# A change to a kernel

A Trainium2 kernel in raw Bass. Each change is traced through the code before it is run; then its result is given, and at the end why.

## The inputs

From the reference program:

~~~python
D_MODEL = 2048
BATCH = 1
SEQ = 256
DEPTH = 2
CHUNK = 64
N_MIXERS = 4
HEAD_DIM = 128
MIX_HEADS = D_MODEL // HEAD_DIM
DIFF_QK_DIM = HEAD_DIM // 2
Q_BLOCK = 128
N_BUCKETS = 32
BUCKET_MAX_DIST = 128
GMLP_WIDTH = D_MODEL
GMLP_BLOCK = 128
GMLP_GROUPS = MIX_HEADS
SWA_WINDOW = 128
SWA_WINDOW_CHUNKS = SWA_WINDOW // CHUNK
SWA_KV_HEADS = MIX_HEADS // 4
SSM_WIDTH = D_MODEL // 2
SSM_GROUP = 16
SSM_GROUPS = SSM_WIDTH // SSM_GROUP
SSM_STATE = 64
MEM_LEN = 256
MEM_HEADS = 4
MEM_WIDTH = MEM_HEADS * HEAD_DIM
FFN_HIDDEN = ((8 * D_MODEL // 3 + 255) // 256) * 256
A_PROJ = 2 * MIX_HEADS * 2 * DIFF_QK_DIM + MIX_HEADS * HEAD_DIM
A_OUT = MIX_HEADS * HEAD_DIM
B_PROJ = 2 * GMLP_WIDTH
B_OUT = GMLP_WIDTH
C_PROJ = (MIX_HEADS + 2 * SWA_KV_HEADS) * HEAD_DIM
C_OUT = MIX_HEADS * HEAD_DIM
D_PROJ = SSM_WIDTH
D_OUT = SSM_WIDTH
EPS = 1e-6
kernel_name = 'hybrid_chunk_causal_trunk'
~~~

The reference program's inputs, by name, type and shape:

~~~text
x: float32 [1, 256, 2048]
mem: float32 [1, 256, 2048]
rel_bias: float32 [32, 16]
norm_mix_g: float32 [2, 2048]
norm_mem_g: float32 [2, 2048]
norm_ffn_g: float32 [2, 2048]
mem_w_kv: float32 [2, 2048, 1024]
mem_q_norm_g: float32 [2, 128]
mem_k_norm_g: float32 [2, 128]
ffn_w_gate: float32 [2, 2048, 5632]
ffn_w_up: float32 [2, 2048, 5632]
ffn_w_down: float32 [2, 5632, 2048]
a_w_in: float32 [1, 2048, 6656]
a_w_out: float32 [1, 2560, 2048]
a_q_norm_g: float32 [1, 64]
a_k_norm_g: float32 [1, 64]
a_lambda_q1: float32 [1, 64]
a_lambda_k1: float32 [1, 64]
a_lambda_q2: float32 [1, 64]
a_lambda_k2: float32 [1, 64]
a_subln_g: float32 [1, 128]
b_w_in: float32 [1, 2048, 4608]
b_w_out: float32 [1, 2560, 2048]
b_ln_g: float32 [1, 2048]
b_ln_b: float32 [1, 2048]
b_w_s: float32 [1, 16, 128, 128]
b_b_s: float32 [1, 16, 128]
c_w_in: float32 [0, 2048, 3584]
c_w_out: float32 [0, 2560, 2048]
c_q_norm_g: float32 [0, 128]
c_k_norm_g: float32 [0, 128]
c_sinks: float32 [0, 16]
d_w_in: float32 [0, 2048, 1536]
d_w_out: float32 [0, 1536, 2048]
d_lambda_re: float32 [0, 64, 64]
d_lambda_im: float32 [0, 64, 64]
d_log_dt: float32 [0, 64]
d_B_re: float32 [0, 64, 64, 16]
d_B_im: float32 [0, 64, 64, 16]
d_C_re: float32 [0, 64, 16, 64]
d_C_im: float32 [0, 64, 16, 64]
d_D: float32 [0, 64, 16]
d_glu_w: float32 [0, 1024, 2048]
d_glu_b: float32 [0, 2048]
~~~

## The kernel

This version passes the check below. Parts that the changes do not touch are left out, as marked.

~~~python
# ... lines 1 to 3 stand in the diff
import concourse.bass as bass
from concourse import mybir
F32 = mybir.dt.float32
F32R = mybir.dt.float32r
ALU = mybir.AluOpType
ACT = mybir.ActivationFunctionType
AX = mybir.AxisListType
P = 128
D = 2048
SEQ = 256
TOK = SEQ // P
MEM = 256
BLOCK = 512
KT = D // P
# ... lines 18 to 21 left out
FFN = 5632
FT = FFN // P
OT = (D + MEM_HEADS * HD) // P
CHUNK_KT = 2
RING = 4
QT = D // BLOCK
HPB = BLOCK // HD
# ... lines 29 to 35 left out
IN_CHUNKS = KT // CHUNK_KT
OUT_CHUNKS = OT // CHUNK_KT
DOWN_CHUNKS = FT // CHUNK_KT
PAIRS = FFN // BLOCK
A_XQ = 3 * QT
B_XQ = 2 * QT
ROW_MEM, ROW_MIX, ROW_FFN = 0, 2 * KT, 4 * KT
# ... lines 43 to 62 left out
AHEAD = 3
HOOK = 4
CROSS_HOOK = 7
class Plan:
    def __init__(self, units, sevens=(), tail=0):
        self.units, self.sevens = units, sevens
        self.seq = [(u, g) for u in range(units - tail) for g in range(2)]
        self.seq += [(u, g) for g in range(2) for u in range(units - tail, units)]
        self.first = tuple(2 * u for u in sevens)
        self.second = tuple(2 * u + 1 for u in sevens)
        self.after = tuple(2 * u + 2 for u in sevens)
GATE_UP, GATE_UP_FIRST = Plan(IN_CHUNKS, (2, 4, 6)), Plan(IN_CHUNKS, (4, 6))
GATE_UP_LATE, GATE_UP_LAST = Plan(IN_CHUNKS, (2, 6)), Plan(IN_CHUNKS)
LATE = (FT - 4 * HPB) // HPB + 1
GATE_UP_PARTS = tuple(u // 2 for u in GATE_UP.sevens)
MIX_PLACE = {2: 2, 4: 0, 6: 1}
MIX_SPLIT = (4, 6, 2)
GATE_HOOK = 3
PAIR_CHUNKS = 2 * IN_CHUNKS
# ... lines 82 to 87 stand in the diff
DOWN_DONE_T = DOWN_DONE + 2
TURN_PAIRS = 2
APPLY = 2
PIECES = KT // CHUNK_KT
WARMING = (5, 5)
CATCH_UP = (6, 7)
CROSS_UNITS = [(2 * pair, t) for t in range(TOK) for pair in range(MEM_HEADS // 2)]
# ... lines 95 to 100 left out
def unit_steps(at, count, every, transpose_at, output_at):
    def unit(offset):
        n = (at - offset) // every
        return n if (at - offset) % every == 0 and 0 <= n < count else None
# ... lines 105 to 119 left out
def bucket_runs():
    b = t5_bucket(np.arange(REL - 1) - (2 * P - 1))
    runs, start = [], 0
    for r in range(1, REL):
        if r == REL - 1 or b[r] != b[start]:
            runs.append((int(b[start]), start, r))
            start = r
    return runs
class Tally:
    def __init__(self, per_turn):
        self.n = {k: 0 for k in per_turn}
        self.per_turn, self.turn = per_turn, None
    def add(self, name, by=1):
        self.n[name] += by
    def at(self, name, more=0):
        n = self.n[name] + more
        if self.turn is None or self.per_turn[name] == 0:
            return n
        return self.turn * self.per_turn[name] + n
    def enter(self, turn):
        self.turn, self.before = turn, dict(self.n)
    def leave(self, turns):
        for k, per in self.per_turn.items():
            assert self.n[k] - self.before[k] in (0, per), (k, self.n[k] - self.before[k])
            if self.n[k] == self.before[k]:
                continue
            self.n[k] += (turns - 1) * per
        self.turn = None
def trunk(nc, x, mem, rel_bias, norm_mix_g, norm_mem_g, norm_ffn_g, mem_w_kv, mem_q_norm_g,
# ... lines 149 to 152 left out
    with ctx:
        sem = lambda name: ctx.enter_context(nc.semaphore(name))
        sb = lambda name, shape, dt=F32: ctx.enter_context(nc.sbuf_tensor(name, shape, dt))
        x_res = sb("x_res", [P, TOK, D])
        raw = sb("raw", [P, RING, CHUNK_KT, BLOCK])
        w_hi = sb("w_hi", [P, RING, CHUNK_KT, BLOCK], F32R)
        w_lo = sb("w_lo", [P, RING, CHUNK_KT, BLOCK], F32R)
# ... lines 160 to 237 left out
        def buffers(pair):
            if pair >= LATE:
                return [gate_up_sums[0]] * len(GATE_UP_LATE.sevens)
            if pair == 0:
                return [gate_up_sums[1], gate_up_sums[0]]
            return [gate_up_sums[(pair + i) % 2] for i in range(len(GATE_UP.sevens))]
        def plan_of(pair):
            return GATE_UP_FIRST if pair == 0 else GATE_UP if pair < LATE else GATE_UP_LATE if pair < PAIRS - 1 else GATE_UP_LAST
# ... lines 246 to 260 left out
        raw_loaded = [sem(f"raw_loaded{s}") for s in range(RING)]
        hi_ready = sem("hi_ready")
        chunk_split = sem("chunk_split")
# ... lines 264 to 281 left out
        sums = sem("sums")
# ... lines 283 to 290 left out
        step = sem("step")
# ... lines 292 to 305 left out
        first_token_done = sem("first_token_done")
        weights_summed = sem("weights_summed")
        sums_hi = sem("sums_hi")
        sums_split = sem("sums_split")
        sums_used = sem("sums_used")
# ... lines 311 to 323 stand in the diff
        def ring_place(tally):
            n = tally.n["chunk"]
            ring_turn = n // RING
            if tally.turn is not None:
                ring_turn = tally.turn * (tally.per_turn["chunk"] // RING) + ring_turn
            return ring_turn, n % RING
# ... lines 330 to 336 left out
        def pair_banks(pair, first, last):
            sets = [(first, first + 1, O_BANKS, O_BANKS + 1), (last, last + 1, T_BANKS, T_BANKS + 1)]
            return sets[pair % 2], sets[1 - pair % 2]
# ... lines 340 to 343 left out
        def columns(j):
            return slice(j * BLOCK, (j + 1) * BLOCK)
        STREAM_GAIN = (ROW_FFN, ROW_MIX + KT, ROW_FFN + KT)
        ROOTS = [(TOK, N_MEM), (TOK * HPB, None), (TOK, N_MIX0), (TOK * HPB, None), (TOK * HPB, None)]
        for group in range(QT):
            if group >= 2:
                ROOTS.append((TOK * HPB, None))
            ROOTS += [(TOK * BLOCK // QK, None)] * 2
        ROOTS += [(TOK * HPB, None)] * 2
        ROOTS += [(TOK, N_FFN0), (TOK, N_MIX1), (TOK * HPB, None), (TOK, N_LN), (TOK, N_FFN1)]
        GIVEN = {norm: q + 1 for q, (_, norm) in enumerate(ROOTS) if norm is not None}
# ... lines 355 to 357 left out
        def layer_steps(layer, b, cross_step, diff_step):
            if b in ((2, 3), (3, 4))[layer]:
                return (lambda c: cross_step(IN_CHUNKS * (b - 2 - layer) + c)) if cross_step else None, CROSS_HOOK
            if layer == 0 and b >= 4:
                group, third = divmod(b - 4, 3)
                return (lambda c: diff_step(group, IN_CHUNKS * third + c)), DIFF_HOOKS[third]
# ... lines 364 to 368 left out
                return [("outputs", (b - 7) // 3)]
            return []
        SPARE_BLOCK = ("stream", 2)
        DOWN_LAST = ("stream", 2 * QT - 1)
        block = ctx.enter_context(nc.Block())
# ... lines 374 to 386 stand in the diff
                for c in chunks:
                    load(ktiles(w), c * CHUNK_KT, b * BLOCK)
            mem_t = mem[0].rearrange("(t p) n -> p t n", p=P)
            def load_memory(i):
                part = slice(i * CHUNK_KT * P, (i + 1) * CHUNK_KT * P)
                sp.dma_start(side[:, :, part], mem_t[:, :, part]).then_inc(mem_loaded[i], 16)
# ... lines 393 to 397 left out
            for row, count, source in ((ROW_MIX, 2 * KT, norm_mix_g.rearrange("l (k p) -> (l k) p", p=P)),
# ... lines 399 to 401 left out
                sp.dma_start(table[row:row + count, :], source).then_inc(table_loaded, 16)
            for i in range(2):
                part = slice(i * QK, (i + 1) * QK)
                sp.dma_start(table[ROW_AQ:ROW_AQ + 1, part], a_q_norm_g).then_inc(table_loaded, 16)
                sp.dma_start(table[ROW_AK:ROW_AK + 1, part], a_k_norm_g).then_inc(table_loaded, 16)
            for layer in range(2):
                for b in range(2):
                    load_block(mem_w_kv[layer], b, range(PIECES - 2 if (layer, b) == (0, 0) else 0, IN_CHUNKS))
            for layer, (w_in, w_out, blocks) in enumerate(((a_w_in, a_w_out, A_BLOCKS), (b_w_in, b_w_out, B_BLOCKS))):
                for _, _, b in blocks:
                    load_block(w_in[0], b, range(IN_CHUNKS))
                if layer == 0:
                    for b, c in TAIL_CHUNKS + END_CHUNKS:
# ... lines 415 to 426 stand in the diff
        @block.tensor
        def _(pe):
            tally = Tally(per_turn(TURN_PAIRS))
# ... lines 430 to 439 stand in the diff
                    pe.wait_ge(T_free, c + 1)
                steps = [(a, t) for a in range(CHUNK_KT) for t in range(TOK)]
                if token_first:
                    steps.sort(key=lambda at: at[1])
                for a, t in steps:
                    k = order[c] * CHUNK_KT + a
                    rows = slice(t * P, (t + 1) * P)
                    o = bank[outs[t]][:, :]
                    nc.tensor.matmul(o, hi[:, k, rows], w_hi[:, slot, a, :], start=(first and a == 0), stop=False)
                    nc.tensor.matmul(o, hi[:, k, rows], w_lo[:, slot, a, :], start=False, stop=False)
                    last = nc.tensor.matmul(o, lo[:, k, rows], w_hi[:, slot, a, :], start=False,
                                            stop=(last_one and a == CHUNK_KT - 1))
                    if token_first and (a, t) == (CHUNK_KT - 1, 0):
                        last.then_inc(first_token_done, 1)
                last.then_inc(chunk_used, 1)
                tally.add("chunk")
            def transpose4(tile, loaded=None):
                if loaded is not None:
# ... lines 458 to 472 left out
            def tile_of(tensor, j):
                return lambda t, a: tensor[:, t, j * BLOCK + a * P:j * BLOCK + (a + 1) * P]
# ... lines 475 to 484 left out
            def after(kind, j):
# ... lines 486 to 494 left out
                elif kind in ("mem_values", "values", "spatial"):
                    tally.add("evac")
                    pe.wait_ge(evacuated, tally.at("evac"))
                    if kind == "spatial" and j < 2:
                        spatial_weights(j)
            def mix(j):
                tally.add("evac")
                pe.wait_ge(evacuated, tally.at("evac"))
# ... lines 503 to 511 left out
            def run_block(previous, side_T, chunks, ready=(), steps=None, hook=HOOK, order=None, piece_ready=(), end=False):
                base = 2 * parity[0]
                parity[0] ^= 1
                for c in range(chunks):
                    if steps is not None:
                        steps(c)
                    for kind, j in previous:
                        if kind == "gated":
                            if c == hook:
                                mix(j)
                            elif c == hook + 2:
                                transpose4(y_tile)
                        elif c == hook:
                            after(kind, j)
                    product(side_T, (base, base + 1), c, order or range(chunks), c == 0, c == chunks - 1, ready,
                            piece_ready, token_first=(end and c == chunks - 1))
            def three(o, hi, lo, weight_hi, weight_lo, first, last_one):
                nc.tensor.matmul(o, hi, weight_hi, start=first, stop=False)
                nc.tensor.matmul(o, hi, weight_lo, start=False, stop=False)
                return nc.tensor.matmul(o, lo, weight_hi, start=False, stop=last_one)
# ... lines 532 to 538 stand in the diff
                      w_lo[:, slot, 1, :], first, last_one).then_inc(chunk_used, 1)
                tally.add("chunk")
# ... lines 541 to 547 stand in the diff
                      ).then_inc(chunk_used, 1)
                tally.add("chunk")
                pe.wait_ge(sums_split, tally.at("seven", 1))
                for i, o, (a_hi, a_lo), start in (
                        (0, sums[1], mixes[0], first), (3, adds[2], (hi[:, k, P:2 * P], lo[:, k, P:2 * P]), False),
                        (1, sums[3], mixes[2], first), (2, sums[2], mixes[1], first)):
                    if i == 1 and first:
                        pe.wait_ge(T_free, tally.at("t"))
                    last = three(bank[o][:, :], a_hi, a_lo, weights[0][:, i, :], weights[1][:, i, :], start, last_one and i < 3)
                last.then_inc(sums_used, 1)
                tally.add("seven")
            def run_pair(pair, plan, side_T, weights, banks, events, fresh=False, end=False):
                adds, sums = pair_banks(pair, *banks)
                wait(pe, y0_copied, tally.at("partial"))
                wait(pe, partial_made, tally.at("partial"))
                t_banks[0] = sums[2]
                for c, (u, g) in enumerate(plan.seq):
                    for event in events.get(c, ()):
                        after(*event)
                    if c in plan.first:
                        i = plan.first.index(c)
# ... lines 569 to 571 left out
                        seven_first(side_T, u, adds, sums, i == 0, i == len(plan.sevens) - 1)
                    elif c in plan.second:
                        i = plan.second.index(c)
                        seven_second(side_T, u, i % 2 if pair >= PAIRS else MIX_PLACE[u], weights[i], adds, sums, i == 0, i == len(plan.sevens) - 1)
                        if i == len(plan.sevens) - 1:
                            tally.add("partial")
                    else:
                        if plan is GATE_UP_FIRST and c == len(plan.seq) - 1:
# ... lines 580 to 586 stand in the diff
                u = FIRST_UNIT[f"cross {layer}"] + n
                wait(pe, T_free, tally.at("t"))
                wait(pe, exp_done, u)
                for i in range(2):
                    last = nc.tensor.matmul(bank[S_BANK][:, i * MEM:(i + 1) * MEM],
# ... lines 592 to 618 left out
            def cross_step(layer, at):
                s, tr, o = cross_steps(at)
                if o is not None:
                    cross_output(layer, o)
                if s is not None:
# ... lines 624 to 719 left out
            for layer, blocks in enumerate((A_BLOCKS, B_BLOCKS)):
# ... lines 721 to 725 left out
                if layer == 0:
# ... lines 727 to 738 left out
                    for i, (b, c) in enumerate(END_CHUNKS):
# ... lines 740 to 743 left out
                        product(mixer_T, (bases[b], bases[b] + 1), c, OUT_ORDER, c == 0, c == OUT_CHUNKS - 1,
# ... lines 745 to 750 left out
                for j in range(first, QT):
                    run_block(previous, mixer_T, OUT_CHUNKS, (0, OUT_EARLY) if j == 0 else (), order=OUT_ORDER)
                    previous = [("stream", j)]
                banks = (2 * parity[0], 2 * (parity[0] ^ 1))
                run_pair(0, plan_of(0), stream_T, buffers(0), banks, {HOOK: previous}, fresh=True)
                hidden = {GATE_HOOK: [("hidden", 0)]}
                with pe.Fori(0, (LATE - 2) // TURN_PAIRS) as turn:
                    tally.enter(turn)
                    for pair in (1, 2):
                        run_pair(pair, plan_of(pair), stream_T, buffers(pair), banks, hidden)
                    tally.leave((LATE - 2) // TURN_PAIRS)
                for pair in range(LATE - 1, PAIRS):
                    run_pair(pair, plan_of(pair), stream_T, buffers(pair), banks, hidden)
                run_pair(PAIRS, DOWN[0], hidden_T, down_sums[0], banks, hidden, fresh=True)
                if layer == 0:
                    events = {HOOK: [("stream", 0)], DOWN_NEXT: [("stream", 1)],
                              DOWN_DONE_T: [("collected", 0), ("stream", 2)]}
                else:
                    events = {DOWN_NEXT: [("final", 1)]}
                run_pair(PAIRS + 1, DOWN[1], hidden_T, down_sums[1], banks, events, fresh=True, end=(layer == 1))
                parity[0] ^= 1
                previous = [("stream", QT - 1)]
# ... lines 773 to 784 stand in the diff
                act.wait_ge(weights_summed, tally.at("seven", 1))
                nc.scalar.activation(weights[0], weights[2][:, :, :], ACT.Copy).then_inc(sums_hi, 1)
                tally.add("seven")
            def high_mix(place, made=1):
                act.wait_ge(mixes_made, tally.at("mix", made))
                tally.add("mix")
                hi, _, whole = mixes_at[place]
                nc.scalar.activation(hi, whole, ACT.Copy).then_inc(mixes_hi, 1)
            parity = [0]
            t_banks = [T_BANKS]
            def block_banks():
                base = 2 * parity[0]
                parity[0] ^= 1
                act.wait_ge(chunk_used, tally.at("chunk", -AHEAD - 1))
                return base
            def scrap_free():
                wait(act, transposed, tally.at("t"))
                wait(act, sums, tally.at("sums"))
            def norm_squares(base, norm):
                scrap_free()
                for t in range(TOK):
                    if norm is None:
                        last = nc.scalar.activation(y[:, t, :], bank[base + t][:, :], ACT.Square)
                    else:
                        last = nc.scalar.activation(y[:, t, :], bank[base + t][:, :], ACT.Square,
                                                    scale=factor(act, norm, t))
                last.then_inc(squares, 1)
            def high_part(dest, gain_row=None):
                act.wait_ge(transposed, tally.at("t", 1))
                for b in range(2):
                    if gain_row is None:
                        last = nc.scalar.activation(dest[:, 2 * b:2 * b + 2, :], half_T(t_banks[0], b), ACT.Copy)
                    else:
                        for a in (2 * b, 2 * b + 1):
                            last = nc.scalar.activation(dest[:, a, :], ktile(t_banks[0], a), ACT.Copy, scale=col(gain_row(a)))
                    last.then_inc(hi_T, 1)
                tally.add("t")
            def heads_T(dest, gain_row):
                act.wait_ge(transposed, tally.at("t", 1))
                for b in range(2):
                    last = nc.scalar.activation(dest[:, 2 * b:2 * b + 2, :], half_T(T_BANKS, b), ACT.Copy,
                                                scale=col(gain_row))
                last.then_inc(T_free, 1)
                tally.add("t")
            def stream_sums(source, j, ready, value):
                act.wait_ge(ready, value)
# ... lines 831 to 834 left out
                last.then_inc(sums, 1)
                tally.add("sums")
            NORM_OF = {"keys": N_MIX0, "queries": N_MIX0, "values": N_MIX0, "mem_keys": N_MEM, "mem_values": N_MEM}
            def stage1(kind, j, untransposed=0):
# ... lines 839 to 843 left out
                elif kind in ("mem_values", "values"):
                    base = block_banks()
                    for t in range(TOK):
                        dest = mem_v[:, j, t, :] if kind == "mem_values" else v_a[:, j % 2, t, :]
                        last = nc.scalar.activation(dest, bank[base + t][:, :], ACT.Copy,
                                                    scale=factor(act, NORM_OF[kind], t))
# ... lines 850 to 862 left out
            def stage2(kind, j, hidden=None):
# ... lines 864 to 885 left out
                elif kind == "spatial" and j < 2:
                    act.wait_ge(transposed, tally.at("t", 1))
                    for b in range(2):
                        first = 2 * HPB * j + HPB * b
                        last = nc.scalar.activation(ws_T[:, first:first + HPB, :],
                                                    bank[T_BANKS + b][:, :].rearrange("p (a q) -> p a q", a=HPB), ACT.Copy)
                    last.then_inc(T_free, 1)
                    tally.add("t")
            def run_block(previous, chunks, hidden=None, steps=None, hook=HOOK, ahead=AHEAD):
                for c in range(chunks):
                    if c < chunks + ahead - AHEAD:
                        splits(1)
# ... lines 898 to 900 left out
                    if steps is not None:
# ... lines 902 to 905 left out
            def take_pair(adds, layer, from_banks=False):
                if from_banks:
                    act.wait_ge(chunk_used, tally.at("chunk", -AHEAD - 1))
                scrap_free()
                for t in range(TOK):
# ... lines 911 to 914 left out
                    last = nc.scalar.activation(y[:, t, :], source, ACT.Silu, scale=factor(act, (N_FFN0, N_FFN1)[layer], t))
                last.then_inc(evacuated, 1)
            def run_pair(pair, plan, weights, banks, events, mixes=None, end=False, early=()):
                _, sums = pair_banks(pair, *banks)
                t_banks[0] = sums[2]
                for c in range(len(plan.seq)):
                    ahead = c + AHEAD
                    if c in early:
                        for event in events.get(c, ()):
                            event()
                    if ahead in plan.second:
# ... lines 926 to 932 stand in the diff
                    if mixes is not None and c in mixes:
                        i = mixes.index(c)
                        if pair < PAIRS:
                            high_mix(MIX_PLACE[MIX_SPLIT[i]], (2, 2, 1)[i])
                        else:
                            high_mix(i % 2)
                    if plan.sevens and c == plan.second[-1]:
                        act.wait_ge(chunk_used, tally.at("chunk", -RING))
                        nc.scalar.activation(partial[:, 0, :], bank[sums[0]][:, :], ACT.Copy).then_inc(y0_copied, 1)
                        tally.add("partial")
                t_banks[0] = T_BANKS
            def copy_T(u, width):
                act.wait_ge(at_done, u + 1)
                wait(act, o_done, u - 1)
                nc.scalar.activation(at_T[:, u % 2, 0:width], bank[AT_BANK][:, 0:width], ACT.Copy).then_inc(at_copied, 1)
            def cross_step(layer, at):
                s, tr, _ = cross_steps(at)
                if s is not None:
# ... lines 951 to 959 left out
                if tr is not None:
                    copy_T(FIRST_UNIT[f"cross {layer}"] + tr, HPB * P)
            def diff_step(group, at, steps_of=diff_steps):
                s, tr, _ = steps_of(at)
                if tr is not None:
                    copy_T(FIRST_UNIT["diff"] + group * GROUP_UNITS + tr, DIFF_WIDTH)
                if s is not None:
# ... lines 967 to 987 left out
            def memory_piece(i):
                act.wait_ge(transposed, tally.at("t", 1))
                for a in range(CHUNK_KT):
                    last = nc.scalar.activation(mem_T[0][0][:, i * CHUNK_KT + a, :], ktile(T_BANKS + i % 2, a), ACT.Copy,
                                                scale=col(ROW_MEM + i * CHUNK_KT + a))
# ... lines 993 to 1066 left out
            for layer, blocks in enumerate((A_BLOCKS, B_BLOCKS)):
# ... lines 1068 to 1093 left out
                run_pair(0, plan_of(0), buffers(0), banks, {0: [lambda: stage1(*previous[0])], HOOK: [lambda: stage2(*previous[0])]},
                         GATE_UP_HIGH)
                def hidden_events(hidden, adds=None):
                    return {0: [lambda: take_pair(adds, layer, adds is not None)],
                            GATE_HOOK: [lambda: stage2("hidden", layer, hidden)]}
                with act.Fori(0, (LATE - 2) // TURN_PAIRS) as turn:
                    tally.enter(turn)
                    for i in range(TURN_PAIRS):
                        first = turn * (TURN_PAIRS * HPB) + i * HPB
                        run_pair(1 + i, plan_of(1 + i), buffers(1 + i), banks, hidden_events(aT_hi[:, bass.ds(first, HPB), :]),
                                 early=(GATE_HOOK,))
                    tally.leave((LATE - 2) // TURN_PAIRS)
                for pair in range(LATE - 1, PAIRS):
                    run_pair(pair, plan_of(pair), buffers(pair), banks, hidden_events(aT_hi[:, (pair - 1) * HPB:pair * HPB, :]),
                             early=(GATE_HOOK,))
                mixes = [tuple(c - MIX_HIGH for c in plan.first) for plan in DOWN]
                run_pair(PAIRS, DOWN[0], down_sums[0], banks,
                         hidden_events(aT_hi[:, FT - HPB:FT, :], pair_banks(PAIRS - 1, *banks)[0]), mixes[0])
# ... lines 1112 to 1117 left out
                run_pair(PAIRS + 1, DOWN[1], down_sums[1], banks, events, mixes[1], end=(layer == 1))
# ... lines 1119 to 1125 left out
        def _(dve):
            tally = Tally(per_turn(TURN_PAIRS))
            def link(ins):
                ins.then_inc(step, 1)
                tally.add("step")
                dve.wait_ge(step, tally.at("step"))
# ... lines 1132 to 1137 stand in the diff
                    tally.add("chunk")
            last_buffer = [None]
            def sum_weights(weights):
                ring_turn, slot = ring_place(tally)
                b11, b21, b12, b22 = range(CHUNK_KT * slot, CHUNK_KT * slot + 4)
                total = weights[2]
                for s in (slot, slot + 1):
                    dve.wait_ge(raw_loaded[s], ring_turn * 16 + 16)
                wait(dve, sums_used, tally.at("seven", 0 if weights is last_buffer[0] else -1))
                last_buffer[0] = weights
                link(nc.vector.tensor_tensor(total[:, 0:2, :], raw_tiles[:, b22:b21:-1, :], raw_tiles[:, b21:b22 + 1:2, :],
                                             ALU.subtract))
                link(nc.vector.tensor_tensor(total[:, 2, :], raw_tiles[:, b12, :], total[:, 0, :], ALU.subtract))
                nc.vector.tensor_tensor(total[:, 3, :], raw_tiles[:, b11, :], total[:, 2, :], ALU.subtract
                                        ).then_inc(weights_summed, 1)
            def low_sums(weights):
                hi, lo, total = weights
                dve.wait_ge(sums_hi, tally.at("seven", 1))
                nc.vector.tensor_tensor(lo, total[:, :, :], hi.bitcast(F32), ALU.subtract).then_inc(sums_split, 1)
                tally.add("seven")
            def mix_hidden(i, u):
                place, part = i % 2, slice(u * CHUNK_KT, (u + 1) * CHUNK_KT)
                mixes = mix_raw[:, place, :, :]
                wait(dve, sums_used, tally.at("seven", -1 if i else 0))
                whole = partial[:, 2 * TOK - 1, :].rearrange("p (a q) -> p a q", a=CHUNK_KT)
                link(nc.vector.tensor_tensor(whole, aT_hi[:, part, :].bitcast(F32), aT_lo[:, part, :].bitcast(F32), ALU.add))
                (a11, a21), (a12, a22) = ((whole[:, a, 0:P], whole[:, a, P:2 * P]) for a in range(CHUNK_KT))
# ... lines 1165 to 1175 left out
            def block_banks(ahead=AHEAD + 1, spare=False):
                dve.wait_ge(chunk_used, tally.at("chunk", -ahead))
# ... lines 1178 to 1189 left out
            def norm_sums(groups):
                tally.add("sq")
                dve.wait_ge(squares, tally.at("sq"))
                wait(dve, pow_given, tally.n["pow"])
# ... lines 1194 to 1228 left out
            def low_part(dest, high, gain_row=None, place=None):
                high = high.bitcast(F32)
                for b in range(2):
                    tally.add("split_t")
                    dve.wait_ge(hi_T, tally.at("split_t"))
# ... lines 1234 to 1245 left out
            def norm_of_stream():
                tally.add("sums", QT)
                dve.wait_ge(sums, tally.at("sums"))
                wait(dve, pow_given, tally.n["pow"])
# ... lines 1250 to 1252 left out
            NORM_OF = {"keys": N_MIX0, "queries": N_MIX0, "mem_keys": N_MEM, "outputs": None}
# ... lines 1254 to 1259 left out
            def stage1a(kind, j, ahead=AHEAD + 1):
# ... lines 1261 to 1272 left out
                elif kind == "stream":
                    if (kind, j) == DOWN_LAST:
                        dve.wait_ge(chunk_used, tally.at("chunk", -AHEAD - 1))
                        outs = down_adds[0][1::2]
                    else:
                        base = block_banks(ahead, (kind, j) == SPARE_BLOCK)
                        outs = (base, base + 1)
                    add_stream(j % QT, outs).then_inc(y_ready, 1)
                elif kind == "spatial":
                    block_banks()
                    tally.add("evac")
                    dve.wait_ge(evacuated, tally.at("evac"))
# ... lines 1285 to 1300 left out
            def gated(j):
                tally.add("evac")
                dve.wait_ge(evacuated, tally.at("evac"))
# ... lines 1304 to 1346 left out
            def times_gate(layer, ups):
                tally.add("evac")
                dve.wait_ge(evacuated, tally.at("evac"))
# ... lines 1350 to 1353 left out
            def take_pair(adds, layer):
                dve.wait_ge(chunk_used, tally.at("chunk", -AHEAD - 1))
# ... lines 1356 to 1363 left out
            def collect(sums, half=None):
                tally.add("partial")
                dve.wait_ge(y0_copied, tally.at("partial"))
                dve.wait_ge(sums_used, tally.at("seven"))
                y1, y2, y3 = (bank[sums[i]][:, :] for i in (1, 2, 3))
# ... lines 1369 to 1372 left out
                if half is not None:
# ... lines 1374 to 1379 left out
            def run_pair(pair, plan, weights, banks, events, mixes=None, half=None, end=False, early=()):
                sums = pair_banks(pair, *banks)[1]
                t_banks[0] = sums[2]
                for c in range(len(plan.seq)):
                    ahead = c + AHEAD
                    if ahead in plan.first:
                        i = plan.first.index(ahead)
                        if i == 0 and 0 < pair < PAIRS:
                            dve.wait_ge(weights_summed, tally.at("seven", 1))
                            last_buffer[0] = weights[i]
                        else:
                            sum_weights(weights[i])
                    if ahead in plan.after:
                        low_sums(weights[plan.after.index(ahead)])
# ... lines 1394 to 1400 stand in the diff
                            event()
                    if half is not None and c + MIX_MAKE in plan.first:
                        i = plan.first.index(c + MIX_MAKE)
                        mix_hidden(i, plan.sevens[i])
                    if mixes is not None and c in mixes:
                        i = mixes.index(c)
                        low_mix(i % 2 if pair >= PAIRS else MIX_PLACE[MIX_SPLIT[i]])
                    if plan.sevens and c == plan.after[-1]:
                        collect(sums, half)
                t_banks[0] = T_BANKS
            def run_block(previous, chunks, hidden=None, steps=None, hook=HOOK, early=None, ahead=AHEAD):
                for c in range(chunks):
                    if early is not None:
                        early(c)
                    if c < chunks + ahead - AHEAD:
                        splits(1)
                    if steps is not None:
                        steps(c)
                    for kind, j in previous:
# ... lines 1420 to 1423 left out
                        if kind == "gated":
                            if c == hook:
                                gated(j)
                            elif c == hook + 2:
                                stage2(kind, j)
                        elif c == hook:
                            stage2(kind, j, hidden)
            def cross_step(layer, at):
                s, _, _ = cross_steps(at)
                if s is not None:
# ... lines 1434 to 1475 left out
            def memory_part(j):
                hi, lo = mem_T[1]
                for b in range(2):
                    tally.add("split_t")
                    dve.wait_ge(hi_T, tally.at("split_t"))
# ... lines 1481 to 1484 left out
            def memory_piece(i):
                tally.add("split_t")
                dve.wait_ge(hi_T, tally.at("split_t"))
# ... lines 1488 to 1536 left out
            pairs = lam_in[:, :, :].rearrange("p (a b) s -> p a b s", b=2)
            link(nc.vector.tensor_tensor(pairs[:, :, 0, :], pairs[:, :, 0, :], pairs[:, :, 1, :], ALU.mult))
            nc.vector.tensor_reduce(lam[:, 0:2], pairs[:, :, 0, :], AX.X, ALU.add).then_inc(lam_sums, 1)
# ... lines 1540 to 1543 left out
            for layer, blocks in enumerate((A_BLOCKS, B_BLOCKS)):
# ... lines 1545 to 1578 left out
                def take_last():
                    adds = pair_banks(PAIRS - 1, *banks)[0]
                    dve.wait_ge(chunk_used, tally.at("chunk", -AHEAD - 1))
                    times_gate(layer, [bank[adds[2 * t + 1]][:, :] for t in range(TOK)])
                with dve.Fori(0, (LATE - 2) // TURN_PAIRS) as turn:
                    tally.enter(turn)
                    for i in range(TURN_PAIRS):
                        first = turn * (TURN_PAIRS * HPB) + i * HPB
                        run_pair(1 + i, plan_of(1 + i), buffers(1 + i), banks, hidden_events(1 + i, bass.ds(first, HPB)),
                                 early=(GATE_HOOK,))
                    tally.leave((LATE - 2) // TURN_PAIRS)
                for pair in range(LATE - 1, PAIRS):
                    run_pair(pair, plan_of(pair), buffers(pair), banks, hidden_events(pair, slice((pair - 1) * HPB, pair * HPB)),
                             early=(GATE_HOOK,))
                mixes = [tuple(c - MIX_LOW for c in plan.first) for plan in DOWN]
                events = hidden_events(PAIRS, slice(FT - HPB, FT))
                events[0] = [take_last]
                run_pair(PAIRS, DOWN[0], down_sums[0], banks, events, mixes[0], half=0)
                first_adds = pair_banks(PAIRS, *banks)[0]
                down_adds[0] = pair_banks(PAIRS + 1, *banks)[0]
                ready = y_ready if layer == 0 else x_final
                def take_first():
                    dve.wait_ge(chunk_used, tally.at("chunk", -AHEAD - 1))
                    for j in range(2):
                        last = add_stream(j, first_adds[j::2])
                    last.then_inc(ready, 2)
                def take_third():
                    dve.wait_ge(chunk_used, tally.at("chunk", -AHEAD - 1))
                    add_stream(2, down_adds[0][0::2]).then_inc(ready, 1)
# ... lines 1608 to 1611 left out
                run_pair(PAIRS + 1, DOWN[1], down_sums[1], banks, events, mixes[1], half=1, end=(layer == 1))
                parity[0] ^= 1
                previous = [DOWN_LAST]
            for t in range(TOK):
                if t == 0:
                    dve.wait_ge(first_token_done, 1)
                else:
                    dve.wait_ge(chunk_used, tally.at("chunk"))
                x = x_res[:, t, columns(QT - 1)]
# ... lines 1621 to 1627 stand in the diff
                pool.wait_ge(pool_step, tally.at("step"))
            def sum_weights(weights, used):
                ring_turn, slot = ring_place(tally)
                b11, b21, b12, b22 = range(CHUNK_KT * slot, CHUNK_KT * slot + 4)
                total = weights[2]
                for s in (slot, slot + 1):
                    pool.wait_ge(raw_loaded[s], ring_turn * 16 + 16)
                wait(pool, sums_used, used)
                link(nc.gpsimd.tensor_tensor(total[:, 0:2, :], raw_tiles[:, b22:b21:-1, :], raw_tiles[:, b21:b22 + 1:2, :],
                                             ALU.subtract))
                link(nc.gpsimd.tensor_tensor(total[:, 2, :], raw_tiles[:, b12, :], total[:, 0, :], ALU.subtract))
                nc.gpsimd.tensor_tensor(total[:, 3, :], raw_tiles[:, b11, :], total[:, 2, :], ALU.subtract
# ... lines 1640 to 1647 stand in the diff
            link(nc.gpsimd.memset(ident[:, :], 0.0))
            nc.gpsimd.affine_select(out=ident[:, :], in_=ident[:, :], compare_op=ALU.not_equal, fill=1.0, base=0,
                                    pattern=[[-1, P]], channel_multiplier=1).then_inc(consts, 1)
            pool.wait_ge(biasT_loaded, 16)
            for bucket, first, end in bucket_runs():
                last = nc.gpsimd.tensor_copy(rel_row[:, REL - 1 - end:REL - 1 - first], biasT[:, bucket:bucket + 1].to_broadcast([HEADS, end - first]))
            last.then_inc(rel_made, 1)
            for q, (count, norm) in enumerate(ROOTS):
                pool.wait_ge(pow_asked, q + 1)
                dest = pow_out[:, q % 2, 0:count] if norm is None else rstd[:, norm, :]
                nc.gpsimd.tensor_tensor(dest, pow_in[:, q % 2, 0:count], halves[:, 0:count], ALU.pow
                                        ).then_inc(pow_given, 1)
                if norm in (N_FFN0, N_FFN1):
                    layer = (N_FFN0, N_FFN1).index(norm)
                    blocks = 4 + sum(len(b) for b in (A_BLOCKS, B_BLOCKS)[:layer + 1])
                    tally.n["chunk"] = (IN_CHUNKS * blocks + QT * OUT_CHUNKS * (layer + 1) + PAIR_CHUNKS
# ... lines 1664 to 1675 stand in the diff
        "a_k_norm_g", "a_lambda_q1", "a_lambda_k1", "a_lambda_q2", "a_lambda_k2", "a_subln_g",
        "b_w_in", "b_w_out", "b_ln_g", "b_ln_b", "b_w_s", "b_b_s"]
def kernel(**inputs):
    import numpy as _np
    import concourse.bacc as _bacc
    from concourse import mybir as _mybir
    from concourse.bass_utils import run_bass_kernel_spmd as _run
    nc = _bacc.Bacc("TRN2", target_bir_lowering=False, num_devices=1, dynamic_dma_scratch_size=1024)
    arrays, args = {}, []
    for name in _INS:
        a = _np.ascontiguousarray(inputs[name])
        arrays[f"in_{name}_dram"] = a
        args.append(nc.dram_tensor(f"in_{name}_dram", a.shape, _mybir.dt.from_np(a.dtype), kind="ExternalInput").ap())
    args.append(nc.dram_tensor("out_0_dram", (1, SEQ, D), _mybir.dt.float32, kind="ExternalOutput").ap())
# ... lines 1690 to 1692 left out
~~~

## The check

Each version is built for the chip and then run in the instruction-level simulator with its race detector on. The run must end, and the outputs must be finite and agree with the reference within bounds. A version can fail by a data race, a semaphore race, a deadlock, NaN or inf, wrong values, a read of memory that it has not written, or a refusal by the build. The simulator fills memory that was never written with NaN and refuses most reads of bytes that still belong to an earlier tile.

## Change 1, to the kernel above

~~~diff
--- before.py
+++ after.py
@@ -1,3 +1,4 @@
+import collections
 import math
 from contextlib import ExitStack
 import numpy as np
@@ -82,6 +83,7 @@
 TAIL_UNITS = 4
 DOWN = (Plan(DOWN_CHUNKS, (4, 6, 9, 11, 14, 16, 19)), Plan(DOWN_CHUNKS, (5, 7, 10, 12, 15, 17), TAIL_UNITS))
 MIX_MAKE, MIX_HIGH, MIX_LOW = 6, 5, 4
+ADDED = (3, 6, 7, 10, 11)
 GATE_UP_HIGH, GATE_UP_LOW = (1, 6, 8), (2, 7, 9)
 DOWN_NEXT = 7
 DOWN_DONE = 2 * DOWN_CHUNKS - TAIL_UNITS
@@ -311,13 +313,17 @@
         memory_kept = sem("memory_kept")
         memory_split = sem("memory_split")
         mixes_made = sem("mixes_made")
+        negated = sem("negated")
+        low_added = [sem(f"low_added{s}") for s in range(RING)]
         mixes_hi = sem("mixes_hi")
         mixes_split = sem("mixes_split")
         y0_copied = sem("y0_copied")
         partial_made = sem("partial_made")
         gate_summed = sem("gate_summed")
         def per_turn(pairs):
-            return dict(chunk=PAIR_CHUNKS * pairs, t=pairs, y=pairs, split_t=2 * pairs, evac=pairs, sq=0, sums=0, pow=0,
+            by_slot = {f"added{s}": pairs * sum(c % RING == s for c in ADDED) for s in range(RING)}
+            return dict(by_slot, split=(PAIR_CHUNKS - len(ADDED)) * pairs, negated=len(ADDED) * pairs,
+                        chunk=PAIR_CHUNKS * pairs, t=pairs, y=pairs, split_t=2 * pairs, evac=pairs, sq=0, sums=0, pow=0,
                         step=(2 * len(GATE_UP.sevens) + 1) * pairs, seven=len(GATE_UP.sevens) * pairs, partial=pairs,
                         gate=TOK * pairs, mix=0)
         assert PAIR_CHUNKS % RING == 0
@@ -374,13 +380,20 @@
         @block.sync
         def _(sp):
             tally = Tally(per_turn(1))
-            def load(w, k0, first_col):
+            kinds = collections.deque([False] * RING, RING)
+            def load(w, k0, first_col, added=False):
                 ring_turn, slot = ring_place(tally)
                 if tally.turn is not None or ring_turn > 0:
-                    sp.wait_ge(chunk_split, tally.at("chunk", 1 - RING))
+                    if kinds[0]:
+                        sp.wait_ge(hi_ready, tally.at("chunk", 1 - RING))
+                        sp.wait_ge(low_added[slot], tally.at(f"added{slot}") * 16)
+                    else:
+                        sp.wait_ge(chunk_split, tally.at("split", -sum(not kind for kind in list(kinds)[1:])))
                 sp.dma_start(raw[:, slot], w[:, k0:k0 + CHUNK_KT, bass.ds(first_col, BLOCK)]
                              ).then_inc(raw_loaded[slot], 16)
                 tally.add("chunk")
+                tally.add(f"added{slot}" if added else "split")
+                kinds.append(added)
             def ktiles(w):
                 return w.rearrange("(k p) n -> p k n", p=P)
             def load_block(w, b, chunks):
@@ -415,12 +428,15 @@
                         load_block(w_out[0], b, [OUT_ORDER[c]])
                 for b in range(3 if layer == 0 else 0, QT):
                     load_block(w_out[0], b, OUT_ORDER)
-                with sp.Fori(0, PAIRS) as pair:
+                for c in range(IN_CHUNKS):
+                    for w in (ffn_w_gate, ffn_w_up):
+                        load(ktiles(w[layer]), c * CHUNK_KT, 0)
+                with sp.Fori(0, PAIRS - 1) as pair:
                     tally.enter(pair)
                     for c in range(IN_CHUNKS):
-                        for w in (ffn_w_gate, ffn_w_up):
-                            load(ktiles(w[layer]), c * CHUNK_KT, pair * BLOCK)
-                    tally.leave(PAIRS)
+                        for g, w in enumerate((ffn_w_gate, ffn_w_up)):
+                            load(ktiles(w[layer]), c * CHUNK_KT, pair * BLOCK + BLOCK, 2 * c + g in ADDED)
+                    tally.leave(PAIRS - 1)
                 for half, plan in enumerate(DOWN):
                     for u, g in plan.seq:
                         load_block(ffn_w_down[layer], 2 * half + g, [u])
@@ -430,10 +446,18 @@
             parity = [0]
             t_banks = [T_BANKS]
             asked = dict(cross_scores=0, diff_scores=0, transposed=0)
-            def product(side_T, outs, c, order, first, last_one, ready=(), piece_ready=(), token_first=False):
+            def weights_ready(slot, added=False):
+                if added:
+                    pe.wait_ge(hi_ready, tally.at("chunk", 1))
+                    pe.wait_ge(low_added[slot], tally.at(f"added{slot}", 1) * 16)
+                    tally.add(f"added{slot}")
+                else:
+                    pe.wait_ge(chunk_split, tally.at("split", 1))
+                    tally.add("split")
+            def product(side_T, outs, c, order, first, last_one, ready=(), piece_ready=(), token_first=False, added=False):
                 hi, lo = side_T
                 _, slot = ring_place(tally)
-                pe.wait_ge(chunk_split, tally.at("chunk", 1))
+                weights_ready(slot, added)
                 if c in ready:
                     pe.wait_ge(T_free, tally.at("t"))
                 if c in piece_ready:
@@ -532,7 +556,7 @@
             def seven_first(side_T, u, adds, sums, first, last_one):
                 hi, lo = side_T
                 _, slot = ring_place(tally)
-                pe.wait_ge(chunk_split, tally.at("chunk", 1))
+                weights_ready(slot)
                 k = u * CHUNK_KT
                 three(bank[adds[0]][:, :], hi[:, k, 0:P], lo[:, k, 0:P], w_hi[:, slot, 0, :], w_lo[:, slot, 0, :], False, False)
                 three(bank[sums[0]][:, :], hi[:, k + 1, 0:P], lo[:, k + 1, 0:P], w_hi[:, slot, 1, :],
@@ -541,7 +565,7 @@
             def seven_second(side_T, u, place, weights, adds, sums, first, last_one):
                 hi, lo = side_T
                 _, slot = ring_place(tally)
-                pe.wait_ge(chunk_split, tally.at("chunk", 1))
+                weights_ready(slot)
                 k = u * CHUNK_KT
                 mixes = [(mixes_at[place][0][:, i, :], mixes_at[place][1][:, i, :]) for i in range(4)]
                 three(bank[adds[1]][:, :], *mixes[3], w_hi[:, slot, 0, :], w_lo[:, slot, 0, :], False, False
@@ -580,7 +604,7 @@
                             tally.add("mix")
                             pe.wait_ge(mixes_split, tally.at("mix"))
                         product(side_T, (adds[g], adds[2 + g]), u, range(plan.units), u == 0, u == plan.units - 1,
-                                token_first=(end and c == len(plan.seq) - 1))
+                                token_first=(end and c == len(plan.seq) - 1), added=(0 < pair < PAIRS and c in ADDED))
                 t_banks[0] = T_BANKS
             def cross_scores(layer, n):
                 h0, t = CROSS_UNITS[n]
@@ -773,12 +797,14 @@
         @block.scalar
         def _(act):
             tally = Tally(per_turn(TURN_PAIRS))
-            def splits(count, tiles=CHUNK_KT):
+            def splits(count, tiles=CHUNK_KT, added=False):
                 for _ in range(count):
                     ring_turn, slot = ring_place(tally)
                     act.wait_ge(raw_loaded[slot], ring_turn * 16 + 16)
                     if tally.turn is not None or ring_turn > 0:
                         act.wait_ge(chunk_used, tally.at("chunk", 1 - RING))
+                    if added:
+                        nc.scalar.activation(w_lo[:, slot], raw[:, slot], ACT.Copy, scale=-1.0).then_inc(negated, 1)
                     nc.scalar.activation(w_hi[:, slot, 0:tiles], raw[:, slot, 0:tiles], ACT.Copy).then_inc(hi_ready, 1)
                     tally.add("chunk")
             def high_sums(weights):
@@ -926,7 +952,7 @@
                         splits(1, 1)
                         high_sums(weights[plan.second.index(ahead)])
                     elif not end or ahead < len(plan.seq):
-                        splits(1)
+                        splits(1, added=(0 < pair < PAIRS and ahead in ADDED))
                     if c not in early:
                         for event in events.get(c, ()):
                             event()
@@ -1132,6 +1158,7 @@
             def splits(count, tiles=CHUNK_KT):
                 for _ in range(count):
                     _, slot = ring_place(tally)
+                    tally.add("split")
                     dve.wait_ge(hi_ready, tally.at("chunk", 1))
                     nc.vector.tensor_tensor(w_lo[:, slot, 0:tiles], raw[:, slot, 0:tiles], w_hi[:, slot, 0:tiles].bitcast(F32),
                                             ALU.subtract).then_inc(chunk_split, 1)
@@ -1394,7 +1421,9 @@
                     if c in early:
                         for event in events.get(c, ()):
                             event()
-                    if not end or ahead < len(plan.seq):
+                    if 0 < pair < PAIRS and ahead in ADDED:
+                        tally.add("chunk")
+                    elif not end or ahead < len(plan.seq):
                         splits(1, 1 if ahead in plan.second else CHUNK_KT)
                     if c not in early:
                         for event in events.get(c, ()):
@@ -1621,7 +1650,8 @@
                 nc.vector.tensor_tensor(x, bank[down_adds[0][2 * t + 1]][:, :], x, ALU.add).then_inc(x_final, 1)
         @block.gpsimd
         def _(pool):
-            tally = Tally(dict(step=2 * TURN_PAIRS, chunk=PAIR_CHUNKS * TURN_PAIRS, seven=len(GATE_UP.sevens) * TURN_PAIRS))
+            tally = Tally(dict(step=2 * TURN_PAIRS, chunk=PAIR_CHUNKS * TURN_PAIRS, seven=len(GATE_UP.sevens) * TURN_PAIRS,
+                               negated=len(ADDED) * TURN_PAIRS))
             def link(ins):
                 ins.then_inc(pool_step, 1)
                 tally.add("step")
@@ -1640,8 +1670,16 @@
                                         ).then_inc(weights_summed, 1)
             def sum_pair(pair):
                 start = tally.n["chunk"]
-                tally.n["chunk"] = start + plan_of(pair).first[0]
-                sum_weights(buffers(pair)[0], tally.at("seven", 0 if buffers(pair)[0] is buffers(pair - 1)[-1] else -1))
+                if plan_of(pair).sevens:
+                    tally.n["chunk"] = start + plan_of(pair).first[0]
+                if plan_of(pair).sevens:
+                    sum_weights(buffers(pair)[0], tally.at("seven", 0 if buffers(pair)[0] is buffers(pair - 1)[-1] else -1))
+                for c in ADDED:
+                    slot = c % RING
+                    tally.add("negated")
+                    pool.wait_ge(negated, tally.at("negated"))
+                    nc.gpsimd.dma_start(w_lo[:, slot].bitcast(F32), raw[:, slot], accum_op=ALU.add
+                                        ).then_inc(low_added[slot], 16)
                 tally.n["chunk"] = start + PAIR_CHUNKS
                 tally.add("seven", len(plan_of(pair).sevens))
             nc.gpsimd.memset(halves[:, :], -0.5)
@@ -1664,12 +1702,7 @@
                                         + layer * (PAIRS * PAIR_CHUNKS + QT * DOWN_CHUNKS))
                     per_layer = sum(len(plan_of(p).sevens) for p in range(PAIRS)) + sum(len(p.sevens) for p in DOWN)
                     tally.n["seven"] = layer * per_layer + len(GATE_UP_FIRST.sevens)
-                    with pool.Fori(0, (LATE - 2) // TURN_PAIRS) as turn:
-                        tally.enter(turn)
-                        for pair in (1, 2):
-                            sum_pair(pair)
-                        tally.leave((LATE - 2) // TURN_PAIRS)
-                    for pair in range(LATE - 1, PAIRS - 1):
+                    for pair in range(1, PAIRS):
                         sum_pair(pair)
 _INS = ["x", "mem", "rel_bias", "norm_mix_g", "norm_mem_g", "norm_ffn_g", "mem_w_kv", "mem_q_norm_g",
         "mem_k_norm_g", "ffn_w_gate", "ffn_w_up", "ffn_w_down", "a_w_in", "a_w_out", "a_q_norm_g",
~~~

### Trace

1. The diff in order.
 - Import of `collections`; `ADDED = (3, 6, 7, 10, 11)` names chunk positions inside a gate/up pair.
 - Semaphores `negated` and `low_added[0..3]`; `per_turn` gains `split`, `negated`, `added0..3`.
 - SP: `load` gates refilling `raw` on the kind of the chunk four earlier; pair 0 is peeled, and the loop has `PAIRS - 1` trips.
 - PE: `weights_ready` replaces the `chunk_split` wait in `product`, `seven_first` and `seven_second`.
 - ACT: added chunks first write `w_lo = -raw`, rounded.
 - DVE: added chunks are skipped and `split` is counted.
 - Pool: five accumulating DMAs per pair, raw into `w_lo`; its Fori is unrolled over pairs 1 to 10.

2. Constants. KT=16, IN_CHUNKS=8, PAIR_CHUNKS=16, FT=44, PAIRS=11, LATE=8. GATE_UP has first (4,8,12) and second (5,9,13); LATE has (4,12) and (5,13); LAST has none. No ADDED position is a seven, so every added chunk goes through `product`. Slots: 3, 7, 11 use slot 3 and 6, 10 use slot 2. Does pool's `slot = c % RING` agree with the global index? Pool's start is 8·blocks + 40·(layer+1) + 16 + layer·(176+88), a multiple of 4, so it does.

3. Tally sums. `added2`=2 and `added3`=3 per pair, `split`=11.
 - SP adds 16, 11, 2, 3 per trip with `per_turn(1)`.
 - PE adds 32, 22, 4, 6 per two-pair turn.
 - DVE covers positions 3..18 per pair: 13−5 plus 3 = 11 splits, 22 per turn.
 - ACT adds no split key, which `leave` accepts as 0. Pool never enters a turn, so its counts are absolute. These checks close.

4. SP's refill waits. Before a load, `kinds[0]` describes the chunk four back.
 - Load 3: the last three are unadded; base+3−3 = base, meaning everything through the previous pair's chunk 15. Correct.
 - Load 6: splits loaded are base+5 (0,1,2,4,5); of 3,4,5 two are unadded, so base+3, through chunk 2. Correct.
 - Load 7: `kinds[0]` is chunk 3, added. It waits `hi_ready` through chunk 3 and `low_added[3]` at (3·turn+1)·16. Correct.
 - Load 14 waits for chunk 10, the second use of slot 2: (2·turn+2)·16.
 The loop is traced once: is `kinds` on entry right for later trips? On entry it holds pair 0's positions 12..15, all False; every trip ends with 12..15 False too. The same holds after the loop. In layer 1, `leave` has scaled the counts to 30 and 20, so values continue.

5. Who may still read `raw` when an added slot is refilled? ACT's two activations and the accumulate. The second activation raises `hi_ready`, ACT is strict FIFO, and the DMA's own completion covers its source read. The Pool weight sum reads only chunks 4 and 5; DVE waits `weights_summed` before splitting chunk 4, and that chunk is still refilled behind `chunk_split`. DVE's later sums precede splits 8 and 12, also kept.

6. The `w_lo` chain for chunk 3. ACT waits `raw_loaded`, then `chunk_used` at chunk+1−4, so PE is finished with the slot's former contents; PE itself had waited for the former writer. ACT writes −round(raw) and raises `negated`. Pool does `pool.wait_ge(negated, ...)`, then `nc.gpsimd.dma_start(w_lo[:, slot].bitcast(F32), raw[:, slot], accum_op=ALU.add)`. The Trainium skill's DMA page warns that an accumulate reads its destination and writes it later, with nothing holding the bytes between. Does anything else write there meanwhile? DVE skips the chunk; ACT's next write of that slot waits for `chunk_used`, raised only after PE waited for `low_added`. Nothing does.
 The sum is raw − hi, as the old subtraction gave, provided rounding is symmetric in sign. Scale −1.0 is exact.

7. Semaphore meaning. Can another DMA's early pieces satisfy a wait on `low_added[3]`? The DMA page's warning concerns two DMAs in flight on one semaphore. Chunk 7's accumulate needs chunk 7 negated, whose load waits for chunk 3's full count, and whose ACT write waits for PE's use of chunk 3. One is in flight per slot, and both waiters have passed the earlier value. `negated` rises in ACT order, and Pool consumes 3, 6, 7, 10, 11 in that order: 5 per pair, 50 per layer, absolute.

8. Deadlock on Pool. `sum_pair` sums chunks 4 and 5 before issuing chunk 3's accumulate. Could that sum need chunk 3? Load 4 needs split 0 and load 5 needs split 1; ACT on those needs PE's chunks 12 and 13 of the previous pair. `sums_used` needs earlier sevens of the previous pair, or all of them for pair 9, whose buffer repeats; the latest is PE's chunk 13 of pair 8. None needs this pair's chunk 3. After that, chunk 6's load needs split 2, and chunk 7's needs accumulate 3, already issued. DVE's split 4 needs `weights_summed`, issued before. Pair 10 has no sevens, and `if plan_of(pair).sevens` skips the sum. The next `pow` is N_MIX1, a norm of the layer after, so Pool's longer stay does not block it. No cycle.

9. Orders lost with DVE's five increments. Did PE rely on `chunk_split` of an added chunk for DVE's PSUM reads? A pair's adds become the next pair's sums: the transposes at c=3 write `sums[2]` and `sums[3]` behind the `y_ready` wait, and `seven_first` overwrites `sums[0]` at chunk 4. DVE's c=0 events stand before split 4 at c=1, and chunk 4 is unadded, so that wait remains. At c=3 the hidden work is traced before position 6, now skipped, but `seven_second` at chunk 5 has its own `T_free` wait before reusing the transpose banks. For pair 10 followed by the down pair, DVE's splits 8, 9 and 12..15 come later in its FIFO and PE waits for them. The next pair's adds are guarded by `y0_copied` and `partial_made`. Closed on the printed lines.

10. Other visibility. For added chunks PE waits `hi_ready` through that chunk, so `w_hi` is ready, and `low_added` covers `w_lo`. ACT's `added` test uses `ahead`: position 3 falls at c=0 of the same pair, and 16..18 are not in ADDED, so no mismatch with PE's `c` arises. A following DVE split in slot 2 or 3 waits for `hi_ready`, hence ACT's `chunk_used` wait.

11. Legality. The DMA page ties accumulate to GpSimd issue; the bitcast makes both sides float32, so there is no cast. Each side is one 4 KiB run per partition, 1024 elements, below the 2048 given for CCE. With 128 partitions this is nine write descriptors per engine. `dynamic_dma_scratch_size=1024` over 16 partitions is 16 KiB, 1024 descriptors of 16 B against 144 on the write side, if the figure is per partition. Does a matmul reading F32R accept bytes last written as F32? raw − hi is a rounding residue with few significant bits, so the value should survive; the Trainium skill does not say whether the build checks the producer's dtype. This stays open as a refusal risk.

12. Weighing. Counts, slots, refill gates, the accumulate's neighbours and Pool's order all close. The riskiest access is the accumulating DMA into `w_lo`, closed by the `negated` wait before it and the `pe.wait_ge(low_added[slot], ...)` after it. The residual doubt is a build check on the F32 write or on the descriptor space. The forecast is a pass.

Verdict before the run: it passes the check (chance of passing: 77 in 100).

### Result

The version passed the check. It also gave the right result on a Trainium2 chip.

## Why change 1 passed

A near version failed with a data race:

~~~text
RaceCondition: Single-core race (core 0)
WRITE(raw) without proper synchronization with prior op READ(raw) which is Activation instruction #490, but this WRITE is only synchronized with Activation instructions through #489. The current op is SDMA packets on HWDGE queue of SP (qSPDynamicHW) engines 0,1,2,3,4,5,6,7,8,9,10,11,12,13,14,15 (#217 on engine 0).
Prior Instruction I-12819 : ACT Activation out=[dt.float32r@w_hi_set+3072:[[4096, 128], [1, 1024]]] in=[dt.float32@raw_set+3072:[[4096, 128], [1, 1024]], 0, 1, 0] func=ActivationFunctionType.Copy  update:S[hi_ready]++1
[cut]
~~~

From that version to this one:

~~~diff
--- before.py
+++ after.py
@@ -386,4 +386,5 @@
                 if tally.turn is not None or ring_turn > 0:
                     if kinds[0]:
+                        sp.wait_ge(hi_ready, tally.at("chunk", 1 - RING))
                         sp.wait_ge(low_added[slot], tally.at(f"added{slot}") * 16)
                     else:
@@ -448,4 +449,5 @@
             def weights_ready(slot, added=False):
                 if added:
+                    pe.wait_ge(hi_ready, tally.at("chunk", 1))
                     pe.wait_ge(low_added[slot], tally.at(f"added{slot}", 1) * 16)
                     tally.add(f"added{slot}")
@@ -1701,10 +1703,5 @@
                     per_layer = sum(len(plan_of(p).sevens) for p in range(PAIRS)) + sum(len(p.sevens) for p in DOWN)
                     tally.n["seven"] = layer * per_layer + len(GATE_UP_FIRST.sevens)
-                    with pool.Fori(0, (LATE - 2) // TURN_PAIRS) as turn:
-                        tally.enter(turn)
-                        for pair in (1, 2):
-                            sum_pair(pair)
-                        tally.leave((LATE - 2) // TURN_PAIRS)
-                    for pair in range(LATE - 1, PAIRS):
+                    for pair in range(1, PAIRS):
                         sum_pair(pair)
 _INS = ["x", "mem", "rel_bias", "norm_mix_g", "norm_mem_g", "norm_ffn_g", "mem_w_kv", "mem_q_norm_g",
~~~

The easiest place to break is the order after ACT's second activation on an added chunk. ACT writes `w_lo` with scale -1.0 and raises `negated`, then reads `raw` again into `w_hi` and raises `hi_ready`. The Pool DMA waits only for `negated`, so its `low_added` increment covers the first activation and not the second. `low_added` alone therefore says nothing about the second read of `raw` or about `w_hi`.

Two lines close this: `sp.wait_ge(hi_ready, tally.at("chunk", 1 - RING))` before the refill, and `pe.wait_ge(hi_ready, tally.at("chunk", 1))` before the matmuls.

The near version lacks both. Its message shows a HWDGE write of `raw` on SP's queue against Activation #490, with the write synchronized only through #489. I-12819 is the copy at `raw_set+3072`, slot 3 of four 1024-element slots, updating `hi_ready`. That is exactly the second activation; #489 is likely the negating one just before it. The SP line answers this message. The missing PE wait would leave `w_hi` unordered in the same way, which that message does not report. The Pool loop was also unrolled between the two versions; the message does not bear on that.

The trace in hindsight. The forecast was right. Step 5 decided it for `raw`, and step 10 for `w_hi`: `hi_ready` is waited for beside `low_added`.

Step 8 holds: loads 4 and 5 need splits 0 and 1, and ACT on chunks 0 and 1 waits through `chunk_used` for PE's chunks 12 and 13 of the previous pair, so there is no cycle.

Step 3's "leave" remark holds, since a zero change is allowed.

The result settles step 11's doubt: the build accepts the F32 accumulate into `w_lo` and the descriptor space. Step 9 rested partly on left-out lines of the DVE and ACT helpers.

To carry over. When one buffer is read by two instructions and a later engine's completion is chained only to the first, check that whoever refills the buffer or uses the second result is also ordered after the second instruction, for example by a wait on its own semaphore.
